# A change to a kernel

A Trainium2 kernel in raw Bass. Each change is traced through the code before it is run; then its result is given, and at the end why.

## The inputs

From the reference program:

~~~python
D_MODEL = 1024
BATCH = 1
SEQ = 256
DEPTH = 1
GRID_W = 64
CTX_LEN = 256
N_DA_HEADS = 4
DA_HEAD_DIM = 64
DA_V_DIM = 2 * DA_HEAD_DIM
QK_WIDTH = N_DA_HEADS * 2 * DA_HEAD_DIM
ATTN_WIDTH = N_DA_HEADS * DA_V_DIM
N_FOURIER_GROUPS = 4
FOURIER_GROUP_DIM = 128
FOURIER_WIDTH = N_FOURIER_GROUPS * FOURIER_GROUP_DIM
MIX_WIDTH = ATTN_WIDTH + FOURIER_WIDTH
IN_PROJ_WIDTH = 2 * QK_WIDTH + ATTN_WIDTH + FOURIER_WIDTH
ROPE_THETA = 10000.0
ROPE_AXIS_DIM = DA_HEAD_DIM // 2
Q_BLOCK = 128
N_GROUPS = 4
EXPERTS_PER_GROUP = 8
N_EXPERTS = N_GROUPS * EXPERTS_PER_GROUP
TOP_K = 2
D_EXPERT = 512
MOE_BLOCK = 128
N_MOD = 6
EPS = 1e-6
DEPTH_2 = 2
N_MIXERS = 4
D_FF = 2816
REL_BUCKETS = 32
REL_MAX_DIST = 2048
REL_HEADS = 8
A_HEADS = 8
A_HEAD_DIM = D_MODEL // A_HEADS
IDX_HEADS = 8
IDX_DIM = 64
TOPK_MAX = 256
A_SPLITS = (D_MODEL, 2 * D_MODEL, 3 * D_MODEL,
            3 * D_MODEL + IDX_HEADS * IDX_DIM,
            3 * D_MODEL + IDX_HEADS * IDX_DIM + IDX_DIM)
def setup_inputs(seed=0):
    out = dict(first_inputs(seed))
    for name, value in second_inputs(seed + 1).items():
        if name != "x":
            out[name + "_2"] = value
    return out
def setup_inputs(seed=0):
    import zlib
    import numpy as np
    out = dict(_drawn_inputs(seed))
    spreads = {}
    factors = {'g_mix_norm': 2.755,
     'lambda_q1': 3.524,
     'lambda_k1': 5.768,
     'g_subln': 3.322,
     'b_router_group': 5.204,
     'b_router_expert': 5.559,
     'b_b_in_2': 3.993,
     'b_ln_g_2': 3.439,
     'b_ln_b_2': 8.0,
     'g_ffn_norm': 3.057,
     'b_b_sp_2': 3.297}
    for name, (base, spread) in spreads.items():
        noise = np.random.default_rng([zlib.crc32(name.encode()), seed]).standard_normal(out[name].shape)
        drawn = base * np.exp(spread * noise) if base else spread * noise
        out[name] = __import__('jax').numpy.asarray(drawn.astype(out[name].dtype))
    for name, factor in factors.items():
        out[name] = (out[name] * factor).astype(out[name].dtype)
    return out
~~~

## The kernel

This version passes the check below. Parts that the changes do not touch are left out, as marked.

~~~python
import math
from contextlib import ExitStack
import numpy as np
import concourse.bass as bass
from concourse import mybir
ALU = mybir.AluOpType
ACT = mybir.ActivationFunctionType
F32 = mybir.dt.float32
F32R = mybir.dt.float32r
AX_X = mybir.AxisListType.X
P = 128
D = 1024
KT = D // P
T = 256
# ... lines 15 to 17 left out
UW = 256
RING = 4
SPLIT = 3
# ... lines 21 to 26 left out
EX_UNIT = 2048
TAKES = SLOTS
FF = 2816
FFC = FF // UW
# ... lines 31 to 54 left out
U_F = [U_MOE]
# ... lines 56 to 59 left out
U_B = U_F[2] + 3 * FFC
U_BOUT = U_B + 24
U_F.append(U_BOUT + 12)
C_F = [i * FFC for i in range(4)]
C_H = [0, FFC, 2 * FFC, 3 * FFC + 12]
C_HB = 3 * FFC
LOOP = 4
N_UNITS = U_F[3] + 3 * FFC
def gate_unit(u0, ch):
    return u0 if ch == 0 else u0 + 2 + 3 * (ch - 1)
# ... lines 70 to 125 left out
def build(nc, x, c, ctx, c_ctx, w_ada, b_ada, g_mix_norm, g_ffn_norm, w_in, lambda_q1, lambda_k1,
# ... lines 127 to 131 left out
    with stack:
        def sb(name, shape, dt=F32):
            return stack.enter_context(nc.sbuf_tensor(name, shape, dt))
        def sem(name):
            return stack.enter_context(nc.semaphore(name))
        ring = sb("ring", [P, RING, KT * UW])
        xT = sb("xT", [P, KT, T])
        scr = sb("scr", [P, KT * T])
        hT = scr[:, :].rearrange("p (k t) -> p k t", k=KT)
        split_at = nc.sbuf_base
        w_hi, w_lo = sb("w_hi", [P, SPLIT, KT * UW], F32R), sb("w_lo", [P, SPLIT, KT * UW], F32R)
        h_at = nc.sbuf_base
        h_hi, h_lo = sb("h_hi", [P, KT, T], F32R), sb("h_lo", [P, KT, T], F32R)
        hid_at = nc.sbuf_base
        hid_hi, hid_lo = sb("hid_hi", [P, 2, 2, T], F32R), sb("hid_lo", [P, 2, 2, T], F32R)
        gated_at = nc.sbuf_base
        gated = sb("gated", [P, 6 * 512])
        con = sb("con", [P, NCONST])
        cols = sb("cols", [P, 2 * P])
        small = sb("small", [P, 352])
# ... lines 152 to 157 stand in the diff
        def const(name):
            lo, hi = CONSTS[name]
            return con[:, lo:hi]
        sel = const("sel")
        ident, ones, rot, flip = const("ident"), const("ones"), const("rot"), const("flip")
# ... lines 163 to 169 left out
        before, slots = const("before"), const("slots")
        used = [0]
        def area(n, at=None):
            if at is None:
                at = used[0]
# ... lines 175 to 215 left out
        unit_done = sem("unit_done")
# ... lines 217 to 228 left out
        tables_in, modrow_ready, modcol_ps = sem("tables_in"), sem("modrow_ready"), sem("modcol_ps")
        mod_ready = sem("mod_ready")
        sq_ready, ss_ready, std_ready = sem("sq_ready"), sem("ss_ready"), sem("std_ready")
        h_scaled, h_shifted = sem("h_scaled"), sem("h_shifted")
# ... lines 233 to 238 stand in the diff
        mix_hi_ready, mix_lo_ready = sem("mix_hi_ready"), sem("mix_lo_ready")
        grp_ps, grp_out = sem("grp_ps"), sem("grp_out")
        rope_ps, rope_cos, rope_done = sem("rope_ps"), sem("rope_cos"), sem("rope_done")
        sc_ps, max_ready, exp_ready, attn_ready = (sem("sc_ps"), sem("max_ready"), sem("exp_ready"),
# ... lines 243 to 248 left out
        silu_ready, hidden_ready, tail_in = sem("silu_ready"), sem("hidden_ready"), sem("tail_in")
# ... lines 250 to 264 left out
        wsp_in, wsp_masked, wsp_ps, wsp_ready = (sem("wsp_in"), sem("wsp_masked"), sem("wsp_ps"),
                                                 sem("wsp_ready"))
# ... lines 267 to 311 left out
        def ex_slot(j):
# ... lines 313 to 316 left out
            at = 12288 + (j - RING - 2 * SPLIT) * EX_UNIT
# ... lines 318 to 345 left out
        wspT = area(1024).rearrange("p (g t) -> p g t", g=8)
        bspb = area(1024).rearrange("p (g t) -> p g t", g=8)
        wsum = area(1024).rearrange("p (g t) -> p g t", g=8)
        wsp = area(1024).rearrange("p (g t) -> p g t", g=8)
# ... lines 350 to 353 left out
        sil = gated[:, 0:1024].rearrange("p (b m t) -> p b m t", b=2, m=2)
        hid = gated[:, 1024:2048].rearrange("p (b m t) -> p b m t", b=2, m=2)
# ... lines 356 to 405 left out
            return ring[:, u % RING, :].rearrange("p (k f) -> p k f", k=2)
        fin = arena[:, 0:2048]
        sq2 = arena[:, 0:2048]
        std3, rstd3 = arena[:, 2048:2048 + T], arena[:, 2560:2560 + T]
# ... lines 410 to 415 stand in the diff
        def landed(eng, u, i=None):
            n = 16 * (u // RING + 1)
            eng.wait_ge(weights_in[u % RING], n if i is None else i * (16 * TURN // RING) + n)
        TAIL = split_of(U_A + 2)
        def split_high(v, i=None):
# ... lines 421 to 423 left out
            if v >= SPLIT:
                d = unit_of(v - SPLIT) + 1
                nc.scalar.wait_ge(unit_done, d if i is None else i * TURN + d)
# ... lines 427 to 429 left out
            nc.scalar.activation(w_hi[:, v % SPLIT, 0:n], ring[:, u % RING, 0:n], ACT.Copy).then_inc(w_hi_ready, 1)
        def split_low(v, i=None, eng=nc.vector):
# ... lines 432 to 435 left out
            eng.tensor_tensor(w_lo[:, v % SPLIT, 0:n], ring[:, u % RING, 0:n],
                              w_hi[:, v % SPLIT, 0:n].bitcast(F32), ALU.subtract).then_inc(w_lo_ready, 1)
# ... lines 438 to 451 left out
        def _(sp):
            def vacant(u, i=None):
# ... lines 454 to 457 left out
                if v is None or U_IN + 2 <= p < U_IN + 6:
                    sp.wait_ge(unit_done, p + 1 if i is None else i * TURN + (p + 1))
# ... lines 460 to 496 left out
            def expert_pair(p, i):
                for s in range(6):
                    view, lo = (gate_x, up_x, down_x)[s // 2], s % 2 * EX_UNIT
                    for j in range(2):
                        slot = 2 * s + j
                        if p == 0:
                            if slot < RING:
                                sp.wait_ge(w_lo_ready, split_of(U_OUT + slot) + 1)
                            else:
                                sp.wait_ge(unit_done, U_OUT + 4)
# ... lines 507 to 513 left out
            def dense(view, off):
                def at(ch, _, i):
                    return view[off + ch if i is None else i * LOOP + (off + ch)]
# ... lines 517 to 562 left out
        def _(pe):
# ... lines 564 to 566 left out
            def split(u, i=None):
                v = split_of(u)
                pe.wait_ge(w_lo_ready, v + 1 if i is None else i * TURN + (v + 1))
                return v
            def triple(dst, w, x, first, last):
                mm(dst, w[0], x[0], start=first, stop=False, skip_group_check=True)
                mm(dst, w[0], x[1], start=False, stop=False, skip_group_check=True)
                return mm(dst, w[1], x[0], start=False, stop=last, skip_group_check=True)
            def project3(dst, v, fresh=None, ks=range(KT), opens=True, closes=True, src=(h_hi, h_lo)):
                wh, wl = halves(w_hi, v), halves(w_lo, v)
                for k in ks:
                    if fresh is not None:
                        pe.wait_ge(h_lo_ready, fresh + k + 1)
                    for m in range(2):
                        f = slice(m * P, (m + 1) * P)
                        last = triple(dst[:, m * T:(m + 1) * T], (wh[:, k, f], wl[:, k, f]),
                                      (src[0][:, k, :], src[1][:, k, :]), opens and k == ks[0] and m == 0, closes and k == ks[-1])
                return last
# ... lines 585 to 590 stand in the diff
                    pe.wait_ge(h_hi_ready, fresh + k + 1)
                    for m in range(2):
                        f = slice(m * P, (m + 1) * P)
                        high_terms(dst[:, m * T:(m + 1) * T], (wh[:, k, f], wl[:, k, f]), (h_hi[:, k, :],), k == 0 and m == 0)
                for k in range(KT):
                    pe.wait_ge(h_lo_ready, fresh + k + 1)
                    for m in range(2):
                        last = mm(dst[:, m * T:(m + 1) * T], wh[:, k, m * P:(m + 1) * P], h_lo[:, k, :], start=False,
                                  stop=k == KT - 1, skip_group_check=True)
                return last
            def wide(v):
                return tuple(h[:, v % SPLIT, :].rearrange("p (k f) -> p k f", k=KT // 2) for h in (w_hi, w_lo))
            def wide_rows3(banks, v, half, fresh=None):
                wh, wl = wide(v)
                for t in range(TT):
                    r = slice(t * P, (t + 1) * P)
                    for j in range(KT // 2):
                        k = half * (KT // 2) + j
                        if fresh is not None and t == 0:
                            pe.wait_ge(h_hi_ready, fresh + k + 1)
# ... lines 611 to 614 left out
                if fresh is not None:
                    for t in range(TT):
                        r = slice(t * P, (t + 1) * P)
                        for j in range(KT // 2):
                            k = half * (KT // 2) + j
                            if t == 0:
                                pe.wait_ge(h_lo_ready, fresh + k + 1)
                            last = mm(banks[t], h_lo[:, k, r], wh[:, j, :], start=False, stop=False, skip_group_check=True)
                return last
            def project_rows3(dst, v):
                wh, wl = halves(w_hi, v), halves(w_lo, v)
# ... lines 626 to 651 left out
            def totals(j, o):
                pe.wait_ge(sum_ready, j + 1)
                last = mm(o[:, 0:T], ones, sq_sum[:, 0:T], start=True, stop=True)
                if j == 0:
                    last = mm(o[:, T:2 * T], ones, sq_sum[:, T:2 * T], start=True, stop=True)
                if j in (1, 4):
                    for t in range(TT):
                        last = mm(o[:, T + t:T + t + 1], sq_sum[:, t * P:(t + 1) * P], ones[:, 0:1],
                                  start=True, stop=True)
                last.then_inc(ss_ready, 1)
            def ada_rows(u, k, bank):
                arrived(u)
                for gr in range(ADA_GROUPS):
                    last = mm(accf[32 * gr:32 * gr + 32, bank * 512:(bank + 1) * 512], csil[:, k, :],
                              ring[:, u % RING, gr * 512:(gr + 1) * 512], start=(k == 0), stop=(k == KT - 1),
                              skip_group_check=True)
                last.then_inc(unit_done, 1)
            def ada_cols(b):
                pe.wait_ge(modrow_ready, b + 1)
                for m in range(4):
                    at = 1024 + 32 * b + 8 * m
                    last = mm(accf[:, at:at + 8], mod_rows[:, m * P:(m + 1) * P], sel, start=True, stop=True)
                last.then_inc(modcol_ps, 1)
            wkf = wk[:, :, :].rearrange("p b (c t) -> p (b c) t", t=T)
            pe.wait_ge(consts_in, 16)
            pe.wait_ge(c_in, 32)
            nc.tensor.transpose(accf[:, 0:16], rows4[0:16, :], ident[0:16, 0:16]).then_inc(c_ps, 1)
# ... lines 679 to 689 left out
            nc.tensor.transpose(accf[0:64, 256:260], rows3[0:4, :], ident[0:4, 0:4]).then_inc(vec_ps, 1)
# ... lines 691 to 698 left out
            def group(fill, ends_unit=False):
                n = g[0]
                if n >= 4:
                    pe.wait_ge(grp_out, n - 3)
                fill(wk[:, n % 4, :]).then_inc(unit_done if ends_unit else grp_ps, 1)
                g[0] += 1
# ... lines 705 to 709 left out
            pe.wait_ge(std_ready, 1)
# ... lines 711 to 740 left out
            for r in range(4):
                pe.wait_ge(grp_out, r + 1)
                if r == 0:
                    pe.wait_ge(std_ready, 2)
# ... lines 745 to 756 left out
            def over_channels(b, pair):
                for j in range(2):
                    gr = 2 * pair + j
# ... lines 760 to 762 left out
            def own_matrix(b, pair):
                for j in range(2):
                    gr = 2 * pair + j
                    last = mm(b[:, j * T:(j + 1) * T], wfo[:, gr, :], frT[:, gr, :], start=True, stop=True)
                return last
            pe.wait_ge(grp_out, 12)
            for gr in range(4):
                group(lambda b: over_tokens(b, gr))
            pe.wait_ge(grp_out, 16)
            for pair in range(2):
                group(lambda b: over_channels(b, pair))
            pe.wait_ge(grp_out, 18)
# ... lines 775 to 778 left out
            def scores(s):
                h, t = divmod(s, TT)
                if s < 2:
                    pe.wait_ge(grp_out, 20)
# ... lines 783 to 836 left out
            for a in range(3):
                project3(accf[:, a * 512:(a + 1) * 512], part[a], ks=range(4), opens=False).then_inc(unit_done, 1)
            project3(accf[:, 1536:2048], split(U_OUT + 3)).then_inc(unit_done, 1)
# ... lines 840 to 883 left out
            def expert_pair(p, i):
                def at(v, n=1):
                    return v if i is None else i * (2 * n) + v
                def both_in(s):
                    for j in range(2):
                        pe.wait_ge(ex_in[2 * s + j], at(16 * (p + 1), 16))
                pe.wait_ge(xg_ready, at(2 * p + 2, 2))
                pe.wait_ge(spread_ready, at(p + 1))
# ... lines 892 to 900 left out
                if p:
                    pe.wait_ge(y_ready, at(2 * p, 2))
                    scatter(p - 1)
                pe.wait_ge(ex_hidden, at(p + 1))
# ... lines 905 to 909 left out
                pe.wait_ge(turned_ready, at(p + 1))
# ... lines 911 to 934 left out
            with pe.If(pe.value_load(flag[0:1, 0:1], min_val=0, max_val=1)):
# ... lines 936 to 940 left out
                with pe.Fori(0, NE) as i:
                    for half in range(2):
# ... lines 943 to 949 left out
                        for k in range(2):
                            for m in range(KT):
                                last = mm(acc[:, m, :], w[:, k, m * P:(m + 1) * P], fb_hid[:, k, :],
                                          start=False, stop=True, skip_group_check=True)
                        last.then_inc(fb_down, 1)
            def down3(v, x, opens, ends=False):
                wh, wl = halves(w_hi, v, rows=True), halves(w_lo, v, rows=True)
                for m, k in ([(m, k) for m in range(KT) for k in range(2)] if ends else
                             [(m, k) for k in range(2) for m in range(KT)]):
                    f = slice(m * P, (m + 1) * P)
                    last = triple(acc[:, m, :], (wh[:, k, f], wl[:, k, f]), (x[0][:, k, :], x[1][:, k, :]),
                                  opens and k == 0 and m % 2 == 0, True)
                    if ends and k and m in (1, 3, 5):
                        last.then_inc(bank_whole, 1)
                return last
            def swiglu(u0, c0, ch0, n, j_norm, before_last=None):
                fresh = KT * (j_norm + 1)
# ... lines 967 to 989 stand in the diff
                          i is None and ch == FFC - 1).then_inc(unit_done, 1)
                gate_up(u0, 0, None)
                def step(s, i):
                    u = u0 + 2 + 3 * (s - 1)
# ... lines 994 to 997 left out
                with pe.Fori(0, turns) as i:
                    for j in range(LOOP):
# ... lines 1000 to 1012 left out
            def bank_pair():
                n = g[0]
                pe.wait_ge(grp_out, n - 2)
# ... lines 1016 to 1021 left out
            def tail(b):
                v = split(U_A + 2)
                wh, wl = halves(w_hi, v, 136), halves(w_lo, v, 136)
# ... lines 1025 to 1034 left out
            pe.wait_ge(std_ready, 5)
# ... lines 1036 to 1042 left out
            pe.wait_ge(grp_out, g0 + 3)
# ... lines 1044 to 1049 left out
            for a in range(11, 15):
                if a in (11, 13):
                    banks = bank_pair()
                wide_rows3(banks, split(U_A + a), (a - 11) % 2).then_inc(unit_done, 1)
            def a_scores(h):
                if h < 2:
                    pe.wait_ge(grp_out, g0 + 23)
# ... lines 1057 to 1091 left out
            pe.wait_ge(mix_lo_ready, 2 + HEADS2)
            for a in range(4):
                last = project3(accf[:, a * 512:(a + 1) * 512], split(U_AOUT + a), src=(mix_hi, mix_lo))
                last.then_inc(unit_done, 1)
            feed(1, 2)
            def turn_wsp():
                pe.wait_ge(wsp_masked, 1)
                for gr in range(BGROUPS):
                    last = nc.tensor.transpose(wkf[:, 4 + gr // 2, (gr % 2) * P:(gr % 2 + 1) * P], wsp[:, gr, :], ident)
                last.then_inc(wsp_ps, 1)
            feed(2, 3, turn_wsp)
            def close_rows(banks, pair):
                for t in range(TT):
                    last = mm(banks[t], std[0:1, t * P:(t + 1) * P], binrow[0:1, pair * 512:(pair + 1) * 512],
                              start=False, stop=True, skip_group_check=True)
                return last
            first_banks = []
            pe.wait_ge(wsp_ready, 1)
            for a in range(4):
                if a % 2 == 0:
                    first_banks.append(bank_pair())
                wide_rows3(first_banks[-1], split(U_B + a), a % 2, 5 * KT if a < 2 else None).then_inc(unit_done, 1)
                if a == 1:
                    totals(4, accf[:, 1536:2048])
            pe.wait_ge(std_ready, 8)
# ... lines 1117 to 1119 left out
            for j in range(2):
                last = mm(accf[:, j * 512:(j + 1) * 512], ones,
                          wspT[:, 4 * j:4 * j + 4, :].rearrange("p g t -> p (g t)"), start=True, stop=True)
            last.then_inc(w1_ps, 1)
            for a in range(4, 12):
                if a % 2 == 0:
                    banks = bank_pair()
# ... lines 1127 to 1137 stand in the diff
                for j in range(2):
                    f = 2 * q + j
                    for t in range(TT):
                        last = mm(wk[:, q % 4, j * T + t * P:j * T + (t + 1) * P], vB[:, t, f * P:(f + 1) * P],
                                  wspT[:, f // 3, :], start=True, stop=True)
# ... lines 1143 to 1145 left out
            for a in range(12):
                v = split(U_BOUT + a)
                pe.wait_ge(hid_lo_ready, C_HB + a + 1)
                down3(v, (hid_hi[:, a % 2, :, :], hid_lo[:, a % 2, :, :]), a == 0, a == 11).then_inc(unit_done, 1)
# ... lines 1150 to 1161 left out
        def _(act):
# ... lines 1163 to 1177 left out
            A(cols[:, 0:P], accf[:, 16:16 + P], ACT.Copy).then_inc(cols_ready, 1)
            A(cols[:, P + 16:P + NR2], accf[:, 16 + P:NR2 + P], ACT.Copy).then_inc(cols_ready, 1)
            A(lam_cols[0:64, :], accf[0:64, 256:260], ACT.Copy).then_inc(cols_ready, 1)
            def mod_row(b, done, bank):
                act.wait_ge(unit_done, done)
                if b:
                    act.wait_ge(modcol_ps, b)
                A(mod_rows, accf[:, bank * 512:(bank + 1) * 512], ACT.Copy).then_inc(modrow_ready, 1)
# ... lines 1186 to 1190 left out
            def root(n, ps, dst=std):
                act.wait_ge(ss_ready, n + 1)
                A(dst[:, 0:T], ps, ACT.Sqrt, bias=eps_col, scale=1.0 / D).then_inc(std_ready, 1)
# ... lines 1194 to 1204 left out
            def fold(j, gcol, before=lambda c: None):
                for c in range(4):
                    before(c)
                    act.wait_ge(resid_ready, 4 * (j + 1) + c + 1)
                    for k in (2 * c, 2 * c + 1):
                        A(h_hi[:, k, :], xT[:, k, :], ACT.Copy, scale=gcol[:, k:k + 1]).then_inc(h_hi_ready, 1)
# ... lines 1211 to 1215 left out
            def fold_root(j, o):
                act.wait_ge(ss_ready, j + 4)
                n = T + TT if j in (1, 4) else T
                if j == 0:
                    A(std3, o[:, T:2 * T], ACT.Sqrt, bias=eps_col, scale=1.0 / D)
                A(std[:, 0:n], o[:, 0:n], ACT.Sqrt, bias=eps_col if j else eps2_col, scale=1.0 / D).then_inc(std_ready, 1)
# ... lines 1222 to 1227 left out
            A(w_hi[:, 0, 0:KT * UW // 2], ring[:, U_IN % RING, 0:KT * UW // 2], ACT.Copy).then_inc(first_hi, 1)
            act.wait_ge(mod_ready, 1)
            act.wait_ge(x_scaled, 1)
            def scaled_high(k):
                A(h_hi[:, k, :], hT[:, k, :], ACT.Identity, bias=mod[:, k, 0:1],
                  scale=a_mix[:, 0, k:k + 1]).then_inc(h_hi_ready, 1)
            for k in range(KT // 2):
                scaled_high(k)
            A(w_hi[:, 0, KT * UW // 2:], ring[:, U_IN % RING, KT * UW // 2:], ACT.Copy).then_inc(w_hi_ready, 1)
# ... lines 1237 to 1241 left out
            def bank(unit=None):
# ... lines 1243 to 1245 left out
                else:
                    act.wait_ge(unit_done, unit + 1)
                g[0] += 1
                return wk[:, (g[0] - 1) % 4, :]
            def take(dst, unit=None, two=False, scale=1.0):
                b = bank(unit)
                A(dst, b.rearrange("p (k t) -> p k t", k=2) if two else b, ACT.Copy, scale=scale).then_inc(grp_out, 1)
# ... lines 1253 to 1271 left out
            A(reldist[:, :], accf[0:HEADS2, 512:1024], ACT.Copy).then_inc(reldist_sb, 1)
# ... lines 1273 to 1289 left out
            for pair in range(2):
                b = bank()
                A(half(mixT[:, 4 + 2 * pair:6 + 2 * pair, :]), b, ACT.Copy)
                A(half(h_hi[:, 4 + 2 * pair:6 + 2 * pair, :]), b, ACT.Copy).then_inc(grp_out, 1)
# ... lines 1294 to 1301 left out
            def turned(s):
# ... lines 1303 to 1306 left out
                A(attnT[:, h % 2, :, t * P:(t + 1) * P],
                  accf[:, 0:512].rearrange("p (k t) -> p k t", k=4),
                  ACT.Copy).then_inc(at_ready, 1)
            def head_out(h):
                act.wait_ge(pv_ps, h + 1)
                A(heads_o[:, h, :], accf[:, 1536 + (h % 2) * T:1536 + (h % 2 + 1) * T], ACT.Copy).then_inc(pv_ready, 1)
# ... lines 1313 to 1342 left out
            A(h_hi[:, 0:4, :], mixT[:, 0:4, :], ACT.Copy).then_inc(mix_hi_ready, 1)
# ... lines 1344 to 1348 left out
            A(lg, wk[:, 1, 0:128].rearrange("p (t n) -> p t n", t=2)[:, :, 0:36], ACT.Copy).then_inc(rt_sb, 1)
            act.wait_ge(h2_ps, 1)
            A(h2[:, 0, :, :], accf[:, 0:D].rearrange("p (q k) -> p k q", k=KT), ACT.Copy).then_inc(h2_ready, 1)
# ... lines 1352 to 1358 left out
            def gathered(p, i, half):
                n = 2 * p + half + 1
                act.wait_ge(xg_ps, n if i is None else i * 4 + n)
                A(xg[:, p % 2, 4 * half:4 * half + 4, :].rearrange("p k s -> p (k s)"), wk[:, 1, :],
                  ACT.Copy).then_inc(xg_ready, 1)
            def expert_pair(p, i):
                def at(v, n=1):
                    return v if i is None else i * (2 * n) + v
                act.wait_ge(ex_done, at(6 * p + 2, 6))
# ... lines 1368 to 1371 left out
                act.wait_ge(y0_ps, at(p + 1))
                A(y_rows[:, 0:512], wk[:, 2, :], ACT.Copy).then_inc(y_ready, 1)
# ... lines 1374 to 1380 left out
            with act.If(act.value_load(flag[0:1, 0:1], min_val=0, max_val=1)):
                act.wait_ge(gt_ps, 1)
                A(gT[0:NE, :], wk[0:NE, 2, 0:T], ACT.Copy).then_inc(gt_sb, 1)
# ... lines 1384 to 1394 left out
            def swiglu(u0, c0, n, j_norm):
                v0 = split_of(u0)
                def silu(ch, i):
                    def at(v):
                        return v if i is None else i * LOOP + v
                    if ch >= 2:
                        act.wait_ge(hidden_ready, at(c0 + ch - 1))
                    act.wait_ge(gate_scaled, at(c0 + ch + 1))
                    A(sil[:, ch % 2, :, :], sil[:, ch % 2, :, :], ACT.Silu).then_inc(silu_ready, 1)
# ... lines 1404 to 1415 stand in the diff
                        split_high(v + 2 + SPLIT, i)
                step(0, None)
                step(1, None)
                turns, rest = swiglu_steps(n)
                with act.Fori(0, turns) as i:
                    for j in range(LOOP):
# ... lines 1422 to 1427 left out
            swiglu(U_F[0], C_F[0], FFC, 0)
# ... lines 1429 to 1438 left out
            act.wait_ge(grp_out, 24)
            for r in range(8):
                if r >= 2:
                    act.wait_ge(rel_used, r - 1)
                A(relb[:, r % 2, :], bank(), ACT.Relu, scale=64 ** -0.5).then_inc(grp_out, 1)
# ... lines 1444 to 1446 left out
            act.wait_ge(grp_out, 39)
            split_high(VA + 11)
            for pair in range(2):
                split_high(VA + 12 + 2 * pair)
                for t in range(TT):
                    A(vA[:, t, pair * 512:(pair + 1) * 512], bank(U_A + 12 + 2 * pair), ACT.Copy,
                      scale=rstd[:, T + t:T + t + 1]).then_inc(grp_out, 1)
# ... lines 1454 to 1463 left out
            def a_turned(h):
# ... lines 1465 to 1467 left out
                A(ptA[:, h % 2, :, :].rearrange("p k t -> p (k t)"), wk[:, 2 + h % 2, :], ACT.Copy).then_inc(apt_ready, 1)
            def a_out(h):
# ... lines 1470 to 1472 left out
                A(mix_hi[:, h, :], o, ACT.Copy).then_inc(apv_ready, 1)
# ... lines 1474 to 1483 left out
            swiglu(U_F[1], C_F[1], FFC, 2)
            act.wait_ge(resid_ready, 16)
            act.dma_start(wsp, b_w_sp_2[0].rearrange("g t s -> t g s")).then_inc(wsp_in, 16)
            act.dma_start(bspb, b_b_sp_2[0].rearrange("(o g) t -> o g t", o=1).to_broadcast([P, BGROUPS, P])).then_inc(wsp_in, 16)
            fold(3, norm2[:, 24:32])
            split_high(after_feed(1))
            swiglu(U_F[2], C_F[2], FFC, 3)
            act.wait_ge(wsp_ps, 1)
            A(wspT.rearrange("p g t -> p (g t)"), wk[:, 2:4, :].rearrange("p b n -> p (b n)"), ACT.Copy).then_inc(wsp_ready, 1)
            act.dma_start(binrow, b_b_in_2[:, BH:2 * BH]).then_inc(binrow_in, 16)
            fold(4, norm2[:, 32:40])
            split_high(after_feed(2))
            VB = split_of(U_B) + SPLIT
            fold_root(4, accf[:, 1536:2048])
            split_high(VB)
            act.wait_ge(rstd_ready, 5)
            split_high(VB + 1)
            for pair in range(6):
                act.wait_ge(rows_closed, pair + 1)
                for t in range(TT):
                    A(vB[:, t, pair * 512:(pair + 1) * 512], bank(U_B + 2 * pair + 1), ACT.Gelu_apprx_tanh,
                      scale=rstd[:, T + t:T + t + 1], accum_out=stB[:, 6 * t + pair:6 * t + pair + 1]).then_inc(grp_out, 1)
                if pair == 1:
                    act.wait_ge(w1_ps, 1)
                    A(wsum.rearrange("p g t -> p (g t)"), accf[:, 0:1024], ACT.Copy).then_inc(w1_ready, 1)
# ... lines 1509 to 1515 stand in the diff
                             bias=bu_cols[:, 2 * a + m:2 * a + m + 1])
                last.then_inc(u_ready, 1)
                split_high(VB + 12 + a)
# ... lines 1519 to 1530 left out
            def pair_high(q):
                act.wait_ge(sp_done, q + 1)
                if q >= 2:
                    act.wait_ge(unit_done, U_BOUT + q - 1)
                A(hid_hi[:, q % 2, :, :], uB[:, 2 * q:2 * q + 2, :], ACT.Copy).then_inc(hid_hi_ready, 1)
# ... lines 1536 to 1547 left out
            A(fin[:, 0:D], accf[:, 0:D], ACT.Copy).then_inc(fin_sb, 1)
            act.wait_ge(fin_ps, 2)
            A(fin[:, D:2 * D], accf[:, D:2 * D], ACT.Copy).then_inc(fin_sb, 1)
        @block.gpsimd
        def _(pool):
            def low(dst, src, hi, ready):
                nc.gpsimd.tensor_tensor(dst, src, hi.bitcast(F32), ALU.subtract).then_inc(ready, 1)
            def hidden(ch0, n):
                def one(ch, i):
                    pool.wait_ge(hid_hi_ready, ch0 + ch + 1 if i is None else i * LOOP + (ch0 + ch + 1))
# ... lines 1558 to 1566 left out
            pool.wait_ge(unit_done, U_IN + 1)
# ... lines 1568 to 1570 left out
            for r in range(4):
                pool.wait_ge(grp_out, r + 1)
# ... lines 1573 to 1580 left out
            pool.wait_ge(grp_out, 20)
# ... lines 1582 to 1598 left out
        def _(dve):
# ... lines 1600 to 1614 left out
            dve.wait_ge(std_ready, 1)
# ... lines 1616 to 1618 left out
            def modulation(lo, hi):
                for j in range(2):
                    for b in range(lo // 16, hi // 16):
                        at = 1024 + 32 * b
# ... lines 1623 to 1633 left out
            def norm(n, src, dst, gcol):
                dve.wait_ge(std_ready, n + 1)
# ... lines 1636 to 1642 left out
            def shifted_low(k):
                dve.wait_ge(h_hi_ready, k + 1)
                V.tensor_tensor(h_lo[:, k, :], hcT[:, k, :], h_hi[:, k, :].bitcast(F32),
                                ALU.subtract).then_inc(h_lo_ready, 1)
# ... lines 1647 to 1663 left out
            dve.wait_ge(std_ready, 2)
            dve.wait_ge(h_lo_ready, KT)
# ... lines 1666 to 1674 left out
            for r in range(4):
# ... lines 1676 to 1681 left out
                V.tensor_tensor(dst, tmp, ropeb[:, r % 2, :, :], ALU.add).then_inc(rope_done, 1)
# ... lines 1683 to 1686 left out
            def combine(s):
# ... lines 1688 to 1693 left out
                V.scalar_tensor_tensor(attn[:, s % 2, :], prob[:, s % 2, 0, :], rsum[:, s, 0:1], prob[:, s % 2, 1, :],
                                       ALU.mult, ALU.add).then_inc(attn_ready, 1)
# ... lines 1696 to 1703 left out
            V.scalar_tensor_tensor(a_ffn, mod[:, 32:40, 0], 1.0, g_ffn, ALU.add, ALU.mult).then_inc(mod_ready, 1)
# ... lines 1705 to 1717 left out
            for a in range(4):
                dve.wait_ge(unit_done, U_OUT + a + 1)
# ... lines 1720 to 1792 left out
            def expert_pair(p, i):
                def at(v, n=1):
                    return v if i is None else i * (2 * n) + v
                dve.wait_ge(ex_silu, at(p + 1))
                dve.wait_ge(spread_ready, at(p + 1))
                dve.wait_ge(ex_done, at(6 * p + 4, 6))
                V.scalar_tensor_tensor(ex_rows, wk[:, 1, :].rearrange("s (q j) -> s j q", j=4),
                                       slot_gate[:, p % 2:p % 2 + 1], ex_sil, ALU.mult, ALU.mult).then_inc(ex_hidden, 1)
                dve.wait_ge(turned_ps, at(p + 1))
# ... lines 1802 to 1806 left out
                dve.wait_ge(ex_done, at(6 * p + 6, 6))
# ... lines 1808 to 1829 left out
            def fold_low(j, c, gcol):
                for k in (2 * c, 2 * c + 1):
                    dve.wait_ge(h_hi_ready, KT * (j + 1) + k + 1)
                    V.scalar_tensor_tensor(h_lo[:, k, :], xT[:, k, :], gcol[:, k:k + 1], h_hi[:, k, :].bitcast(F32),
                                           ALU.mult, ALU.subtract).then_inc(h_lo_ready, 1)
# ... lines 1835 to 1838 left out
            def fold(j, gcol, resid, next_split=None):
# ... lines 1840 to 1851 left out
                if j == 0:
                    dve.wait_ge(y_done, 4)
                    link(added(sq_sum[:, 0:T], sq2))
                    last = V.scalar_tensor_tensor(sq_sum[:, 0:T], sq_sum[:, T:2 * T], EPS, sq_sum[:, 0:T], ALU.mult,
                                                  ALU.add)
                last.then_inc(sum_ready, 1)
            def fold_root(j):
                dve.wait_ge(std_ready, j + 4)
                n = T + TT if j in (1, 4) else T
                V.reciprocal(rstd[:, 0:n], std[:, 0:n]).then_inc(rstd_ready, 1)
                dve.wait_ge(rstd_ready, j + 1)
            def by_rstd():
# ... lines 1864 to 1894 stand in the diff
                    split_low(v + 1 + SPLIT, i)
                    if ch and (i is not None or ch < n - 1 or u0 == U_F[3]):
                        split_low(v + 2 + SPLIT, i)
                    if ch == 0 and j_norm == 0:
# ... lines 1899 to 1902 left out
                with dve.Fori(0, turns) as i:
                    for j in range(LOOP):
# ... lines 1905 to 1919 left out
            def whole(n, b, done):
                if b < 3:
                    dve.wait_ge(bank_whole, 3 * n + b + 1)
                else:
                    dve.wait_ge(unit_done, done)
            def ffn_resid(n, c):
                m = slice(2 * c, 2 * c + 2)
                whole(n if n < 3 else 4, c, U_F[n] + 3 * FFC)
                V.scalar_tensor_tensor(xT[:, m, :], acc[:, m, :], 0.5, xT[:, m, :], ALU.mult, ALU.add).then_inc(resid_ready, 1)
# ... lines 1929 to 1932 left out
            def scaled_out(dst, a, n, scale=None):
                dve.wait_ge(unit_done, U_A + a + 1)
                dve.wait_ge(grp_out, n)
                b = wk[:, n % 4, :].rearrange("p (k t) -> p k t", k=2)
                if scale is None:
                    V.tensor_tensor(dst, b, by_rstd(), ALU.mult).then_inc(grp_out, 1)
                else:
                    V.scalar_tensor_tensor(dst, b, scale, by_rstd(), ALU.mult, ALU.mult).then_inc(grp_out, 1)
# ... lines 1941 to 1946 left out
            dve.wait_ge(unit_done, U_A + 3)
# ... lines 1948 to 1952 left out
            last.then_inc(grp_out, 1)
# ... lines 1954 to 1958 left out
            for t in range(TT):
                for pair in range(2):
                    for odd in range(2):
                        dve.wait_ge(grp_out, g0 + 5 + r)
# ... lines 1963 to 2011 left out
            def a_resid(a):
                dve.wait_ge(unit_done, U_AOUT + a + 1)
                V.tensor_tensor(xT[:, 2 * a:2 * a + 2, :], acc[:, 2 * a:2 * a + 2, :],
                                xT[:, 2 * a:2 * a + 2, :], ALU.add).then_inc(resid_ready, 1)
# ... lines 2016 to 2027 left out
            for a in range(12):
# ... lines 2029 to 2031 left out
                for f in range(BT):
                    if 2 + f * 10 // BT != a:
                        continue
                    V.scalar_tensor_tensor(affB[:, f, :], wsum[:, f // 3, :], lnb_cols[:, f:f + 1], bspb[:, f // 3, :],
                                           ALU.mult, ALU.add)
            dve.wait_ge(grp_out, 43 + 12)
            link(V.tensor_reduce(out=stB[:, 24:26], in_=stB[:, 0:12].rearrange("p (t a) -> p t a", t=2),
                                 op=ALU.add, axis=AX_X))
            V.tensor_scalar(stB[:, 26:28], stB[:, 24:26], -1.0 / BH, None, ALU.mult).then_inc(ln_mean, 1)
            def scaled_u(a):
# ... lines 2042 to 2049 stand in the diff
            dve.wait_ge(ln_var, 4)
            V.tensor_reduce(out=stB[:, 32:34], in_=stB[:, 28:32].rearrange("p (t a) -> p t a", t=2),
                            op=ALU.add, axis=AX_X).then_inc(ln_mean, 1)
            for a in (19, 20):
# ... lines 2054 to 2057 left out
            for t in range(TT):
                V.tensor_scalar(vB[:, t, :], vB[:, t, :], stB[:, 26 + t:27 + t], stB[:, 36 + t:37 + t],
                                ALU.add, ALU.mult).then_inc(ln_ready, 1)
# ... lines 2061 to 2084 left out
            def b_resid(c):
                m = slice(2 * c, 2 * c + 2)
                whole(3, c, U_BOUT + 12)
                V.tensor_tensor(xT[:, m, :], acc[:, m, :], xT[:, m, :], ALU.add).then_inc(resid_ready, 1)
# ... lines 2089 to 2119 left out
~~~

## The check

Each version is built for the chip and then run in the instruction-level simulator with its race detector on. The run must end, and the outputs must be finite and agree with the reference within bounds. A version can fail by a data race, a semaphore race, a deadlock, NaN or inf, wrong values, a read of memory that it has not written, or a refusal by the build. The simulator fills memory that was never written with NaN and refuses most reads of bytes that still belong to an earlier tile.

## Change 1, to the kernel above

~~~diff
--- before.py
+++ after.py
@@ -152,6 +152,7 @@
         arena = sb("arena", [P, 18432])
         ex_ring = nc.alloc_sbuf_tensor_at("ex_ring", [P, 2 * SPLIT, EX_UNIT], F32, offset=split_at)
         h2 = nc.alloc_sbuf_tensor_at("h2", [P, TT, KT, P], F32, offset=h_at)
+        h_both = nc.alloc_sbuf_tensor_at("h_both", [P, 2, KT, T], F32R, offset=h_at)
         acc = stack.enter_context(nc.psum_tensor("acc", [P, KT, T], F32))
         wk = stack.enter_context(nc.psum_tensor("wk", [P, 4, 512], F32))
         accf = acc[:, :, :].rearrange("p k t -> p (k t)")
@@ -233,6 +234,8 @@
         sum_ready, gate_scaled, y_done = sem("sum_ready"), sem("gate_scaled"), sem("y_done")
         u_ready, ffg_ready, rstd_ready = sem("u_ready"), sem("ffg_ready"), sem("rstd_ready")
         sil_scaled = sem("sil_scaled")
+        gate_summed, up_summed, u_summed = sem("gate_summed"), sem("up_summed"), sem("u_summed")
+        gate_copied, up_copied, u_copied = sem("gate_copied"), sem("up_copied"), sem("u_copied")
         w_hi_ready, w_lo_ready, h_hi_ready, h_lo_ready = (sem("w_hi_ready"), sem("w_lo_ready"), sem("h_hi_ready"),
                                                           sem("h_lo_ready"))
         hid_hi_ready, hid_lo_ready = sem("hid_hi_ready"), sem("hid_lo_ready")
@@ -410,6 +413,8 @@
         mix_hi = nc.alloc_sbuf_tensor_at("mix_hi", [P, KT, T], F32R, offset=gated_at)
         mix_lo = nc.alloc_sbuf_tensor_at("mix_lo", [P, KT, T], F32R, offset=hid_at)
         u_scaled_sb = nc.alloc_sbuf_tensor_at("u_scaled_sb", [P, 2, 2, T], F32, offset=hid_at)
+        u_low = nc.alloc_sbuf_tensor_at("u_low", [P, 2, 2, T], F32, offset=hid_at + 16 * T)
+        gate_low, up_low = (gated[:, 2048 + 512 * q:2560 + 512 * q].rearrange("p (m t) -> p m t", m=2) for q in range(2))
         def halves(hi, v, w=UW, rows=False):
             a = hi[:, v % SPLIT, :]
             return a.rearrange("p (k f) -> p k f", k=2) if rows else a[:, 0:KT * w].rearrange("p (k f) -> p k f", k=KT)
@@ -585,6 +590,31 @@
             def high_terms(dst, w, x, first):
                 mm(dst, w[0], x[0], start=first, stop=False, skip_group_check=True)
                 return mm(dst, w[1], x[0], start=False, stop=False, skip_group_check=True)
+            def halves_apart(banks, v):
+                wh, wl = halves(w_hi, v), halves(w_lo, v)
+                for m in range(2):
+                    f = slice(m * P, (m + 1) * P)
+                    for k in range(KT):
+                        mm(banks[:, m, :], wh[:, k, f], h_both[:, :, k, :], start=k == 0, stop=False,
+                           skip_group_check=True)
+                        last = mm(banks[:, m, T:2 * T], wl[:, k, f], h_hi[:, k, :], start=False, stop=k == KT - 1,
+                                  skip_group_check=True)
+                return last
+            def first_halves_apart(banks, v, fresh):
+                wh, wl = halves(w_hi, v), halves(w_lo, v)
+                for k in range(KT):
+                    pe.wait_ge(h_hi_ready, fresh + k + 1)
+                    for m in range(2):
+                        f = slice(m * P, (m + 1) * P)
+                        mm(banks[:, m, 0:T], wh[:, k, f], h_hi[:, k, :], start=k == 0, stop=False, skip_group_check=True)
+                        mm(banks[:, m, T:2 * T], wl[:, k, f], h_hi[:, k, :], start=False, stop=False,
+                           skip_group_check=True)
+                for k in range(KT):
+                    pe.wait_ge(h_lo_ready, fresh + k + 1)
+                    for m in range(2):
+                        last = mm(banks[:, m, T:2 * T], wh[:, k, m * P:(m + 1) * P], h_lo[:, k, :], start=False,
+                                  stop=k == KT - 1, skip_group_check=True)
+                return last
             def first_project3(dst, v, fresh):
                 wh, wl = halves(w_hi, v), halves(w_lo, v)
                 for k in range(KT):
@@ -967,23 +997,21 @@
                 def gate_up(u, ch, i):
                     for j in range(2):
                         v = split(u + j, i)
-                        if j == 0:
-                            if i is not None:
-                                pe.wait_ge(hidden_ready, i * LOOP + (c0 + ch - 1))
-                            elif ch >= 2:
-                                pe.wait_ge(hidden_ready, c0 + ch - 1)
-                        elif ch == 1 and i is None:
-                            pe.wait_ge(std_ready, j_norm + 4)
-                        o = wk[:, 2 * (ch % 2) + j, :]
+                        if ch:
+                            n = c0 + ch
+                            pe.wait_ge((gate_summed, up_summed)[j], n if i is None else i * LOOP + n)
+                        banks = wk[:, 2 * j:2 * j + 2, :]
                         if ch == 0 and j == 0 and i is None:
-                            last = first_project3(o, v, fresh)
+                            last = first_halves_apart(banks, v, fresh)
                         else:
-                            last = project3(o, v)
+                            last = halves_apart(banks, v)
                         last.then_inc(unit_done, 1)
                         if ch == 0 and j == 1:
-                            totals(j_norm, wk[:, 3, :])
+                            totals(j_norm, accf[:, 0:512])
                 def down(u, ch, i):
                     v = split(u, i)
+                    if ch == 0 and i is None:
+                        pe.wait_ge(std_ready, j_norm + 4)
                     n = ch0 + ch + 1
                     pe.wait_ge(hid_lo_ready, n if i is None else i * LOOP + n)
                     down3(v, (hid_hi[:, ch % 2, :, :], hid_lo[:, ch % 2, :, :]), ch == 0,
@@ -1127,11 +1155,14 @@
                 wide_rows3(banks, split(U_B + a), a % 2).then_inc(unit_done, 1)
                 if a % 2:
                     close_rows(banks, a // 2).then_inc(rows_closed, 1)
-            for a in range(12, 24):
-                v = split(U_B + a)
-                group(lambda b: project3(b, v), ends_unit=True)
+            pe.wait_ge(grp_out, g[0])
+            for a in range(12):
+                v = split(U_B + 12 + a)
+                if a >= 2:
+                    pe.wait_ge(u_summed, a - 1)
+                halves_apart(wk[:, 2 * (a % 2):2 * (a % 2) + 2, :], v).then_inc(unit_done, 1)
             pe.wait_ge(ln_ready, 2)
-            pe.wait_ge(grp_out, g[0])
+            pe.wait_ge(grp_out, g[0] + 12)
             def spatial(q):
                 if q >= 4:
                     pe.wait_ge(sp_done, q - 3)
@@ -1404,12 +1435,22 @@
                 def high(ch, i):
                     act.wait_ge(hidden_ready, c0 + ch + 1 if i is None else i * LOOP + (c0 + ch + 1))
                     A(hid_hi[:, ch % 2, :, :], hid[:, ch % 2, :, :], ACT.Copy).then_inc(hid_hi_ready, 1)
+                def low_half(ch, i, up):
+                    n = c0 + ch
+                    u = gate_unit(u0, ch) + up
+                    act.wait_ge(unit_done, u + 1 if i is None else i * (3 * LOOP) + (u + 1))
+                    if ch:
+                        act.wait_ge((gate_summed, up_summed)[up], n if i is None else i * LOOP + n)
+                    A((gate_low, up_low)[up], wk[:, 2 * up:2 * up + 2, T:2 * T],
+                      ACT.Copy).then_inc((gate_copied, up_copied)[up], 1)
                 def step(ch, i):
                     v = v0 + (0 if ch == 0 else 3 * ch - 1)
+                    low_half(ch, i, 0)
                     split_high(v + SPLIT, i)
                     if ch == 0:
-                        fold_root(j_norm, wk[:, 3, :])
+                        fold_root(j_norm, accf[:, 0:512])
                     silu(ch, i)
+                    low_half(ch, i, 1)
                     split_high(v + 1 + SPLIT, i)
                     high(ch, i)
                     if ch:
@@ -1509,7 +1550,13 @@
                 if pair < 5:
                     split_high(VB + 2 * pair + 2)
                     split_high(VB + 2 * pair + 3)
+            def u_low_half(a):
+                act.wait_ge(unit_done, U_B + 12 + a + 1)
+                if a >= 2:
+                    act.wait_ge(u_summed, a - 1)
+                A(u_low[:, a % 2, :, :], wk[:, 2 * (a % 2):2 * (a % 2) + 2, T:2 * T], ACT.Copy).then_inc(u_copied, 1)
             for a in range(12):
+                u_low_half(a)
                 act.wait_ge(grp_out, 43 + 12 + a + 1)
                 for m in range(2):
                     last = A(uB[:, 2 * a + m, :], u_scaled_sb[:, a % 2, m, :], ACT.Gelu_apprx_tanh,
@@ -1864,31 +1911,39 @@
                 return rstd[:, 0:T].rearrange("p (o t) -> p o t", o=1).to_broadcast([P, 2, T])
             def swiglu(u0, c0, ch0, n, j_norm):
                 v0 = split_of(u0)
-                def scaled(ch, i):
+                def summed(ch, i):
                     u = gate_unit(u0, ch)
                     dve.wait_ge(unit_done, u + 1 if i is None else i * (3 * LOOP) + (u + 1))
-                    V.tensor_tensor(sil[:, ch % 2, :, :], wk[:, 2 * (ch % 2), :].rearrange("p (m t) -> p m t", m=2),
-                                    by_rstd(), ALU.mult).then_inc(gate_scaled, 1)
+                    dve.wait_ge(gate_copied, c0 + ch + 1 if i is None else i * LOOP + (c0 + ch + 1))
+                    V.tensor_tensor(sil[:, ch % 2, :, :], wk[:, 0:2, 0:T], gate_low, ALU.add).then_inc(gate_summed, 1)
+                def scaled(ch, i):
+                    dve.wait_ge(gate_summed, c0 + ch + 1 if i is None else i * LOOP + (c0 + ch + 1))
+                    V.tensor_tensor(sil[:, ch % 2, :, :], sil[:, ch % 2, :, :], by_rstd(),
+                                    ALU.mult).then_inc(gate_scaled, 1)
                 def hidden(ch, i):
                     def at(v):
                         return v if i is None else i * LOOP + v
                     dve.wait_ge(silu_ready, at(c0 + ch + 1))
                     V.tensor_tensor(sil[:, ch % 2, :, :], sil[:, ch % 2, :, :], by_rstd(), ALU.mult).then_inc(sil_scaled, 1)
-                    dve.wait_ge(sil_scaled, at(c0 + ch + 1))
                     u = gate_unit(u0, ch) + 1
                     dve.wait_ge(unit_done, u + 1 if i is None else i * (3 * LOOP) + (u + 1))
                     if ch >= 2:
                         dve.wait_ge(hid_lo_ready, at(ch0 + ch - 1))
-                    V.tensor_tensor(hid[:, ch % 2, :, :], sil[:, ch % 2, :, :],
-                                    wk[:, 2 * (ch % 2) + 1, :].rearrange("p (m t) -> p m t", m=2),
+                    dve.wait_ge(up_copied, at(c0 + ch + 1))
+                    V.tensor_tensor(hid[:, ch % 2, :, :], wk[:, 2:4, 0:T], up_low, ALU.add).then_inc(up_summed, 1)
+                    dve.wait_ge(sil_scaled, at(c0 + ch + 1))
+                    dve.wait_ge(up_summed, at(c0 + ch + 1))
+                    V.tensor_tensor(hid[:, ch % 2, :, :], sil[:, ch % 2, :, :], hid[:, ch % 2, :, :],
                                     ALU.mult).then_inc(hidden_ready, 1)
                 def step(ch, i):
                     v = v0 + (0 if ch == 0 else 3 * ch - 1)
                     if ch == 0:
                         split_low(v + SPLIT, i)
+                        summed(ch, i)
                         fold_root(j_norm)
                         scaled(ch, i)
                     else:
+                        summed(ch, i)
                         scaled(ch, i)
                         split_low(v + SPLIT, i)
                     hidden(ch, i)
@@ -2042,8 +2097,12 @@
                 dve.wait_ge(unit_done, U_B + 12 + a + 1)
                 if a >= 2:
                     dve.wait_ge(u_ready, a - 1)
-                V.tensor_tensor(u_scaled_sb[:, a % 2, :, :], wk[:, (43 + 12 + a) % 4, :].rearrange("p (m t) -> p m t", m=2),
-                                by_rstd(), ALU.mult).then_inc(grp_out, 1)
+                dve.wait_ge(u_copied, a + 1)
+                b = wk[:, 2 * (a % 2):2 * (a % 2) + 2, :]
+                V.tensor_tensor(u_scaled_sb[:, a % 2, :, :], b[:, :, 0:T], u_low[:, a % 2, :, :], ALU.add).then_inc(u_summed, 1)
+                dve.wait_ge(u_summed, a + 1)
+                V.tensor_tensor(u_scaled_sb[:, a % 2, :, :], u_scaled_sb[:, a % 2, :, :], by_rstd(),
+                                ALU.mult).then_inc(grp_out, 1)
             for a in range(12, 19):
                 scaled_u(a - 12)
                 split_low(VB + a)
~~~

### Trace

1. The hunks, in order:
   - Alias `h_both` [P,2,KT,T] at `h_at`.
   - Six semaphores: `gate_/up_/u_summed`, `gate_/up_/u_copied`.
   - `u_low` at `hid_at + 16*T`; `gate_low`, `up_low` in `gated[:, 2048:3072]`.
   - `halves_apart` and `first_halves_apart`, each using two banks, one per m, high product in 0:T and low terms in T:2T.
   - PE `gate_up`: gate in `wk` banks 0,1, up in banks 2,3; `totals` moves to `accf[:, 0:512]`; the `std_ready` wait moves to `down`.
   - PE u loop: bank pairs by `a % 2`.
   - ACT: `low_half`, the new `fold_root` source, `u_low_half`.
   - DVE: `summed`, `hidden`, `scaled_u`.

2. Addresses. `h_hi` takes KT*T*4 = 8192 bytes and `h_lo` follows, so `h_both[:, 1, k, :]` falls on `h_lo[:, k, :]` if the two allocations are adjacent, as their order gives. The producers write under the names `h_hi` and `h_lo`, and the same bytes are read. `gated` has 3072 columns, so `up_low` ends exactly at its end, and `mix_hi` covers only columns 0:2048. `u_low` starts at `hid_at` + 4096, where `u_scaled_sb` ends, and covers `hid_lo`. The next printed use of the hid buffers is `pair_high`, after `act.wait_ge(sp_done, q + 1)`, which comes after the u phase. No overlap found.

3. Arithmetic in a bank. In `halves_apart`, k=0 writes `banks[:, m, :]` (512 columns, one bank) with start, then `wl` adds into T:2T. The sum is hi·hi on the left and hi·lo + lo·hi on the right. In `first_halves_apart`, does the unstarted first write to T:2T pick up old data? The Trainium skill's PSUM page says a starting matmul clears the written bits of the whole bank, so the next write without start overwrites. The start on 0:T at k=0 precedes it for each m, since MATMULs run in program order. The left half never gets `stop=True`; by the same page that flag has no effect on hardware, and every call skips the group check. The moving operand has 2×256 columns, equal to the output's 512. Legal sizes.

4. Gate handshake, `c0`=0. ch=0: PE fills banks 0,1. ACT waits `unit_done`, copies T:2T to `gate_low`, `gate_copied`=1. DVE waits `gate_copied` ≥ 1 and adds, `gate_summed`=1. ch=1: PE waits `gate_summed` ≥ 1 before refilling. ACT likewise waits 1 before overwriting `gate_low`. In a middle trip, ch=5 waits 5; in ch=10, 10. Inside the Fori, each turn makes LOOP=4 increments and the waits add `i * LOOP`. ACT and DVE do not read a bank together, because DVE waits for the copy. Up uses the same scheme with `up_copied`/`up_summed`. The second add into `hid` is followed by `dve.wait_ge(up_summed, ...)` before its read-back.

5. Could the three engines wait in a ring? ACT order: gate copy, split, silu, up copy, split, high. Silu needs `gate_scaled`, which DVE reaches from the gate copy and `rstd`. The up copy needs only the up unit and `up_summed` of ch-1. PE fills up of ch after `up_summed` ≥ ch, which DVE issues in `hidden(ch-1)`. DVE in `hidden(ch)` needs `silu_ready`, then `up_copied`, both available from ACT in that order. For ch=0, `fold_root` needs `totals` after unit u0+1, whose split precedes. The printed waits form no cycle.

6. `totals` into acc bank 0. It waits `sum_ready` ≥ j+1, and the DVE sum comes after the residual reads of acc. ACT's Sqrt reads the bank, then raises `std_ready`; `down` for ch=0 waits `std_ready` ≥ j+4 before its starting matmul. Old chunk 1 had the same threshold. The bank is protected.

7. u phase. a=0 uses banks 0,1 and a=1 banks 2,3; a=2 waits `u_summed` ≥ 1, a=11 waits 10. `pe.wait_ge(grp_out, g[0])` first drains the earlier groups, and later `g[0] + 12` counts the twelve DVE increments, matching the old total. `u_scaled_sb` is rewritten after `u_ready` ≥ a-1, `u_low` after `u_summed` ≥ a-1. Both buffers are rotated correctly.

8. Other users of `wk` around the SwiGLU. `feed(2, 3, turn_wsp)` passes a callback, and `swiglu` has `before_last=None`. The callback writes `wkf[:, 4 + gr // 2, ...]`. `wkf` counts 256-column halves, so 4 to 7 are `wk` banks 2 and 3. Its only wait is `pe.wait_ge(wsp_masked, 1)`, which says nothing of SwiGLU readers. Which banks did the last chunk use? FFC = 2816/256 = 11, so the last is ch=10. Before, `2 * (ch % 2) + j` gave banks 0 and 1, and banks 2,3 belonged to ch=9, whose readers are finished once `down` of 9 has met `hid_lo_ready`. So the callback had free banks ahead of the last down.

9. Now ch=10 has gate in 0,1 and up in 2,3. PE order by the parameter's name: `gate_up(10)`, `down(9)`, `turn_wsp`, `down(10)`. `down(9)` waits for `hid_lo` of chunk 9, not for `up_summed` of chunk 10. ACT's `low_half(10, i, 1)` reads `wk[:, 2:4, T:2*T]` and DVE's add reads `wk[:, 2:4, 0:T]`, each once `unit_done` reaches the up unit. PE's transposes write these banks with no wait on `up_copied` or `up_summed`. The two sides are unordered: same bank, same quadrants, a collision by the PSUM page, and chunk 10's up product may be lost.

10. The exact call place is among the left-out lines. After the last down the callback would be ordered by `hid_lo_ready` of chunk 10, and the fault would vanish. Ahead of the last `gate_up` the transposes would be overwritten while ACT's `wspT` copy, placed after its whole `swiglu`, is pending: also a conflict. The name `before_last` and the old bank parity point to the place in step 9. The diff alters neither the callback nor its wait.

11. Weighing: the new buffers, counts and rotations hold. The one fault found is the `turn_wsp` transposes into banks 2,3 while chunk 10's up halves are still to be read. It is unordered whatever the timing, so the race detector should report it in the third SwiGLU, before any output is compared. The residual doubt is the unprinted call position. A data race is the forecast.

Verdict before the run: it fails with a data race (chance of passing: 14 in 100).

### Result

The version read memory that it had not written, or went out of bounds.

~~~text
RuntimeError: Attempt to read data for sbuf tensor h_both_51 (id: 22) accessed memory that's potentially conflicting with
  - h_hi (line 134, 
~~~

## Trying a fix

The message, cut after `h_hi (line 134, `, says that a read through `h_both` met bytes that belong to `h_hi`. The change places `h_both` at `h_at` as a separate tensor, while `fold` and `fold_low` still write `h_hi` and `h_lo`. The first `halves_apart` matmul then reads `h_both[:, :, k, :]`, a name nobody has written. Step 2 found the addresses right but took shared bytes for enough. The repair must give one tensor to writers and readers: allocating `h_both` and making `h_hi` and `h_lo` its views does so at one place. `u_low` and `u_scaled_sb` are written and read under their own names. Step 9's separate fault is also closed: `turn_wsp` must wait for chunk 10's up sum, count `C_F[2] + FFC` = 22 + 11 = 33.

~~~diff
--- before.py
+++ after.py
@@ -142,5 +142,6 @@
         w_hi, w_lo = sb("w_hi", [P, SPLIT, KT * UW], F32R), sb("w_lo", [P, SPLIT, KT * UW], F32R)
         h_at = nc.sbuf_base
-        h_hi, h_lo = sb("h_hi", [P, KT, T], F32R), sb("h_lo", [P, KT, T], F32R)
+        h_both = sb("h_both", [P, 2, KT, T], F32R)
+        h_hi, h_lo = h_both[:, 0, :, :], h_both[:, 1, :, :]
         hid_at = nc.sbuf_base
         hid_hi, hid_lo = sb("hid_hi", [P, 2, 2, T], F32R), sb("hid_lo", [P, 2, 2, T], F32R)
@@ -153,5 +154,4 @@
         ex_ring = nc.alloc_sbuf_tensor_at("ex_ring", [P, 2 * SPLIT, EX_UNIT], F32, offset=split_at)
         h2 = nc.alloc_sbuf_tensor_at("h2", [P, TT, KT, P], F32, offset=h_at)
-        h_both = nc.alloc_sbuf_tensor_at("h_both", [P, 2, KT, T], F32R, offset=h_at)
         acc = stack.enter_context(nc.psum_tensor("acc", [P, KT, T], F32))
         wk = stack.enter_context(nc.psum_tensor("wk", [P, 4, 512], F32))
@@ -1125,4 +1125,5 @@
             def turn_wsp():
                 pe.wait_ge(wsp_masked, 1)
+                pe.wait_ge(up_summed, C_F[2] + FFC)
                 for gr in range(BGROUPS):
                     last = nc.tensor.transpose(wkf[:, 4 + gr // 2, (gr % 2) * P:(gr % 2 + 1) * P], wsp[:, gr, :], ident)
~~~

The two views keep the old addresses and the same 16384 bytes, so later offsets stay and the wide read meets bytes written through its own tensor. The new wait follows both readers of banks 2 and 3, since the DVE add itself waits for `up_copied`. It would deadlock only if the callback ran before chunk 10's up unit, which the old banks make unlikely. Left-out uses of `h_hi` or of `gated[:, 2048:3072]` remain the main risk. Chance of passing: 74 in 100.

The patched version passed the check.

The run confirms that the patched version passes the check; it was not run on a chip. One tensor with two views removes the reported refusal and keeps the wide read. The views change no address and no instruction, so for that refusal the patch only quiets the check. The added wait in `turn_wsp` is a real order: it puts the transposes after the reads of chunk 10's up product, which lies in the same banks. No run tested it alone, and its need rests on a call place among left-out lines, so the try says too much where it speaks of "Step 9's separate fault". The pass rules out only a place ahead of chunk 10's up matmuls, where the wait could not be met.

## Why change 1 failed

The deciding rule comes from the check: most reads, under a new name, of bytes that still belong to another SBUF tensor are refused, a matmul's moving operand here included. Before the change, the printed matmuls read `h_hi` and `h_lo` under the names that wrote them, which protected these lines. By the code, the refused read would fetch the right bytes on a chip (not run).

The trace in hindsight. Step 2 went wrong. It saw that "The producers write under the names `h_hi` and `h_lo`, and the same bytes are read", and closed with "No overlap found", taking equal addresses as enough.

Step 11 repeated the error with "the new buffers, counts and rotations hold", which is false of `h_both`. It forecast a data race in the third SwiGLU, although the alias is already read in the first.

The second fault of steps 8 to 10 is a separate matter: its call place is not printed, and no run reported it. The patched version orders the transposes after chunk 10's up sum, so its pass does not show whether the race was there without that wait.

To carry over. When a change adds a second SBUF tensor over live ones with `alloc_sbuf_tensor_at`, check that its bytes are written under the new name before its first read. Matching addresses and complete waits alone do not satisfy this simulator; for the refused read, views of one tensor do.
